# A change to a kernel

A Trainium2 kernel in raw Bass. Each change is traced through the code before it is run; then its result is given, and at the end why.

## The inputs

From the reference program:

~~~python
D_MODEL = 1024
BATCH = 1
SEQ = 1024
DEPTH = 1
EPS = 1e-6
POOL_WINDOWS = (2, 4, 8, 16)
POOL_GROUP = D_MODEL // 8
POOL_WIDTH = len(POOL_WINDOWS) * POOL_GROUP
DIL_PAIRS = ((128, 1), (512, 4), (2048, 16))
DIL_HEADS_PER_GROUP = 4
DIL_HEADS = len(DIL_PAIRS) * DIL_HEADS_PER_GROUP
DIL_HEAD_DIM = 64
DIL_QKV_WIDTH = DIL_HEADS * DIL_HEAD_DIM
DIL_OUT_WIDTH = DIL_HEADS_PER_GROUP * DIL_HEAD_DIM
REL_BUCKETS = 32
REL_MAX_DIST = 2048
SB_HEADS = 4
SB_HEAD_DIM = 128
SB_WIDTH = SB_HEADS * SB_HEAD_DIM
SB_BLOCK = 128
S5_WIDTH = D_MODEL // 2
S5_CH = 16
S5_GROUPS = S5_WIDTH // S5_CH
S5_STATE = 64
FFN_HIDDEN = ((8 * D_MODEL + 3 * 256 - 1) // (3 * 256)) * 256
N_BRANCHES = 4
IN_WIDTH = POOL_WIDTH + 3 * DIL_QKV_WIDTH + 3 * SB_WIDTH + S5_WIDTH
BRANCH_WIDTHS = (POOL_WIDTH, DIL_OUT_WIDTH, SB_WIDTH, S5_WIDTH)
BRANCH_WIDTH = sum(BRANCH_WIDTHS)
DN_HEAD_DIM = 128
DN_WIDTH = D_MODEL // 2
DN_HEADS = DN_WIDTH // DN_HEAD_DIM
SHORT_CONV = 4
GLA_VAL_DIM = 128
def setup_inputs(seed=0):
    out = dict(first_inputs(seed))
    for name, value in second_inputs(seed + 1).items():
        if name != "x":
            out[name + "_2"] = value
    return out
def setup_inputs(seed=0):
    import zlib
    import numpy as np
    out = dict(_drawn_inputs(seed))
    spreads = {}
    factors = {'pool_scale': 3.018,
     's5_a_re': 200.0,
     's5_a_im': 62.72,
     's5_log_dt': 64.0,
     's5_b_re': 64.0,
     's5_b_im': 64.0,
     's5_c_re': 64.0,
     's5_c_im': 64.0,
     'ffn_norm_g': 2.955}
    for name, (base, spread) in spreads.items():
        noise = np.random.default_rng([zlib.crc32(name.encode()), seed]).standard_normal(out[name].shape)
        drawn = base * np.exp(spread * noise) if base else spread * noise
        out[name] = jnp.asarray(drawn.astype(out[name].dtype))
    for name, factor in factors.items():
        out[name] = (out[name] * factor).astype(out[name].dtype)
    return out
~~~

## The kernel

This version passes the check below. Parts that the changes do not touch are left out, as marked.

~~~python
import math
import numpy as np
import concourse.bass as bass
from concourse import mybir
from concourse.alu_op_type import AluOpType as ALU
F32 = mybir.dt.float32
F32R = mybir.dt.float32r
I32 = mybir.dt.int32
ACT = mybir.ActivationFunctionType
AXX = mybir.AxisListType.X
T = 1024
NEG = -1.0e30
# ... lines 13 to 34 left out
def shape_constants():
# ... lines 36 to 48 left out
    c["scanm"] = np.broadcast_to((np.arange(T) % 64 != 0).astype(np.float32), (128, T))
    c["tpos"] = np.broadcast_to(np.arange(T, dtype=np.float32), (128, T))
# ... lines 51 to 82 left out
        for ft in fts:
            plan.append((name, ft, k0, kt))
    def merge(b, kt, beside=()):
        for ft in range(9):
# ... lines 87 to 133 left out
    return PLAN[i][0].endswith(("_s12", "_s34"))
def last_sums(i):
    for j in range(i + 1, min(i + 4, len(PLAN))):
        if PLAN[j][0].endswith("_s34"):
            return j
def used_part(i):
    if i + 2 < len(PLAN) and PLAN[i + 2][0].endswith("_s34"):
        return slice(4, 8)
    return slice(0, PLAN[i][3])
TB = 4 * T
# ... lines 144 to 161 stand in the diff
    "hidden": "f1_h f2_h",
    "silu": "f1_silu f2_silu f2_tap hn_m",
    "sums_pool": "w_sum t_sum sv_w sv_c22 t1_add",
    "seven_pe": "sv_1 sv_5 sv_7",
    "seven_act": "sv_p1 sv_p5 t_hi",
    "seven_dve": "sv_u2 sv_u3 sv_c11 sv_c21 sv_c12 t_lo",
    "dil_pe": "dil_s dil_t dil_o",
    "dil_act": "dil_q dil_k dil_v dil_e dil_p",
    "dil_dve": "dil_sb dil_m dil_oc dil_vt",
    "sb_pe": "sb_s sb_e sb_o",
# ... lines 172 to 186 left out
class Signals:
    def __init__(self, new):
        self.new, self.sems, self.now, self.value, self.written = new, {}, {}, {}, False
    def count(self, kind, which, by):
        name = SEMAPHORE.get(kind, kind)
        n = self.now[name] = self.now.get(name, 0) + by
# ... lines 193 to 200 left out
    def give(self, kind, *which):
        return self.count(kind, which, 1)
    def land(self, kind, *which):
        return self.count(kind, which, 16)
    def at(self, kind, which):
        return SEMAPHORE.get(kind, kind), self.value[kind, which] if self.written else 0
class Counted:
    def then_inc(self, *a):
        return self
    def activation(self, *a, **k):
        return self
# ... lines 212 to 217 left out
    def matmul(self, *a, **k):
        return self
# ... lines 220 to 223 left out
    def preload_act_table_set(self, *a, **k):
        return self
    def reciprocal(self, *a, **k):
        return self
    def scalar_tensor_tensor(self, *a, **k):
        return self
# ... lines 230 to 233 left out
    def tensor_scalar(self, *a, **k):
        return self
    def tensor_tensor(self, *a, **k):
        return self
# ... lines 238 to 241 left out
class Engine:
    def __init__(self, e, signals, own):
        self.e, self.signals, self.own, self.n, self.past, self.products = e, signals, own, 0, {}, 0
    def wait_ge(self, kind, *which):
        if (kind, which) == (self.own, (0,)):
            return
        name, value = self.signals.at(kind, which)
        if value > self.past.get(name, 0):
            self.e.wait_ge(self.signals.sems[name], value)
            self.past[name] = value
# ... lines 252 to 257 left out
    def next_product(self, name, ft, k0=0):
# ... lines 259 to 265 left out
    def take(self, pe, ring, name, *until):
        p = ring[0]
        ring.append(ring.pop(0))
        for x in self.read_by.get(p, ()):
            pe.wait_ge(*x)
        self.read_by[p] = until
        self.place[name] = p
        return self.aps[p]
    def of(self, name):
        return self.aps[self.place[name]]
def build(nc, A, out, scr, spill, bsc, hid):
    from contextlib import ExitStack
    ctx = ExitStack()
    with ctx:
        sig = Signals(lambda kind: ctx.enter_context(nc.semaphore(kind)))
        give, land = sig.give, sig.land
        named = [0]
        def mem(name, addr, shape, dt=F32):
            named[0] += 1
            h = nc.alloc_sbuf_tensor_at(f"{name}_{named[0]}", list(shape), dt, offset=addr)
            return h[tuple(slice(None) for _ in shape)]
        def tile(name, addr, dt=F32):
            return mem(name, addr, [128, T], dt)
        PS = ctx.enter_context(nc.psum_tensor("PS", [128, 8, 512], F32))
# ... lines 290 to 292 left out
        bank = Pairs(banks)
# ... lines 294 to 299 left out
        ones = mem("ones", base + 2752, [128, 128])
# ... lines 301 to 305 left out
        base0 = ring_at + 9 * TB
# ... lines 307 to 332 left out
        def weights_lo(dve, i):
            ks = used_part(i)
            dve.wait_ge("w_hi", i)
            dve.e.tensor_tensor(wlos[i % RING][:, ks, :], raws[i % RING][:, ks, :],
                                whis[i % RING][:, ks, :].bitcast(F32), ALU.subtract).then_inc(*give("w_lo", i))
        def begin_sp(sp, name, ft, k0=0):
# ... lines 339 to 342 left out
        def begin_act(act, name, ft, k0=0):
# ... lines 344 to 347 left out
        def begin_dve(dve, name, ft, k0=0):
# ... lines 349 to 353 left out
        half = [slice(0, 512), slice(512, 1024)]
# ... lines 355 to 357 left out
        def half_steps(pe, i, ps, xs, hf, order=None, done=True):
# ... lines 359 to 397 left out
        def inverse_root(act, dst, src, n, signal, tables=True):
            if tables:
                act.e.preload_act_table_set("natural_log_exp_and_others")
            act.wait_ge("c_eps")
            act.e.activation(dst, src, ACT.Ln, scale=1.0 / n, bias=epsc).then_inc(*give(signal[0] + "_ln", *signal[1:]))
            act.wait_ge(signal[0] + "_ln", *signal[1:])
            act.e.activation(dst, dst, ACT.Exp, scale=-0.5).then_inc(*give(*signal))
        def hi_of(act, dst, src, *signal):
            act.e.copy(dst, src).then_inc(*give(*signal))
        def lo_of(dve, dst, src, hi, *signal):
            dve.e.tensor_tensor(dst, src, hi.bitcast(F32), ALU.subtract).then_inc(*give(*signal))
# ... lines 409 to 416 left out
        X = mem("x", heap, [128, 8, T])
# ... lines 418 to 441 left out
        def input_pe(pe):
            total = psum.take(pe, [2], "x_ss", ("xn_rstd_ln", 1))
            pe.wait_ge("c_ones")
            for k in range(8):
                pe.wait_ge("x_sq", k, 0)
                pe.e.matmul(total[:, half[0]], ones, xtmp[k % 3][:, half[0]], start=(k == 0), stop=(k == 7)).then_inc(*give("x_ss", k, 0))
# ... lines 448 to 450 left out
            for k in range(8):
                next(steps[0])
                next(steps[1])
                if 3 <= k < 7:
                    pe.wait_ge("x_add", k - 3)
                    pe.e.matmul(total[:, half[1]], ones, squared[2 * k - 6], start=(k == 3), stop=(k == 6)).then_inc(*give("x_ss", k - 3, 1))
# ... lines 457 to 459 left out
            for g in range(2):
                pe.e.matmul(rows[0:4, 512 * g:512 * g + 384], relb[:, 4 * g:4 * g + 4], hot[:, 384 * g:384 * g + 384], start=True, stop=True).then_inc(*give("bias_mm", g))
            rows = psum.take(pe, [2], "bias2", ("bias_row", 2))
            pe.e.matmul(rows[0:4, 0:384], relb[:, 8:12], hot[:, 768:1152], start=True, stop=True).then_inc(*give("bias_mm", 2))
            drive([half_steps(pe, i, ps, XNH, 1) for i, ps in first])
        def input_act(act):
            act.e.preload_act_table_set("natural_log_exp_and_others")
            def square(k, hf):
                act.wait_ge(f"away{k}", "x", 1) if hf else act.wait_ge(f"lane{k}", "x")
                if k >= 3 and not hf:
                    act.wait_ge("x_ss", k - 3, 0)
                into = squared[k] if hf else xtmp[k % 3][:, half[0]]
                act.e.activation(into, X[:, k, half[hf]], ACT.Square).then_inc(*give("x_sq", k, hf))
            def root(hf):
                act.wait_ge("x_ss", 3 if hf else 7, hf)
# ... lines 475 to 494 left out
        def input_dve(dve):
            dve.e.memset(ones, 1.0).then_inc(*give("c_ones"))
# ... lines 497 to 503 left out
            for hf in range(2):
                dve.wait_ge("xn_rstd", hf)
                for k in range(8):
# ... lines 507 to 513 left out
                    if 2 <= k < 6 and not hf:
                        j = k - 2
                        dve.wait_ge("x_sq", 2 * j + 1, 1)
# ... lines 517 to 519 left out
            for g in range(3):
                dve.wait_ge("bias_mm", g)
# ... lines 522 to 677 left out
        for hf in range(2):
# ... lines 679 to 825 left out
        def s5_act(act):
# ... lines 827 to 845 left out
            for hf in range(2):
# ... lines 847 to 866 left out
                act.e.activation(work[0], work[3], ACT.Sin, scale=2 * math.pi).then_inc(*give("s5_sin", hf, 0))
                act.wait_ge("s5_turn", hf, 1)
                act.e.activation(work[1], work[4], ACT.Sin, scale=2 * math.pi).then_inc(*give("s5_sin", hf, 1))
# ... lines 870 to 895 left out
        def s5_dve(dve):
# ... lines 897 to 899 left out
            for hf in range(2):
# ... lines 901 to 913 left out
                dve.e.scalar_tensor_tensor(flat4(y), flat4(y), -1.0, flat4(cltmp), ALU.mult, ALU.subtract).then_inc(*give("s5_cl", hf))
            dve.wait_ge("s5_cl", 1)
            dve.wait_ge("bsc")
            for hf in range(2):
# ... lines 918 to 930 left out
                dve.e.tensor_tensor(wr, wr, wt, ALU.subtract).then_inc(*give("s5_w", hf, 0))
# ... lines 932 to 960 left out
                dve.e.tensor_tensor(Q, P, Q, ALU.subtract).then_inc(*give("s5_turn", hf, 0))
# ... lines 962 to 965 left out
                dve.e.tensor_tensor(R, P, R, ALU.subtract).then_inc(*give("s5_turn", hf, 1))
# ... lines 967 to 991 left out
                dve.e.tensor_tensor(H[0][:, :, 1:128], v8(P)[:, :, 0:127], v8(R)[:, :, 0:127], ALU.subtract).then_inc(*give("s5_h", hf, 0))
# ... lines 993 to 1019 left out
        def cond_sp(sp, j0):
            adr, _ = COND[j0]
            def load(i):
# ... lines 1023 to 1025 left out
                sp.e.dma_start(adr[i % 3], A["w_ada"][k, :, j * T:(j + 1) * T]).then_inc(*land(f"adr{i % 3}", j0, i))
# ... lines 1027 to 1035 left out
        def cond_dve(dve, j0):
            adr, ada = COND[j0]
            for i in range(16):
# ... lines 1039 to 1047 left out
                if k == 7:
# ... lines 1049 to 1051 left out
                    dve.wait_ge("ada_mm", j)
# ... lines 1053 to 1058 left out
        def cond_pe(pe, j0):
            _, ada = COND[j0]
            for i in range(16):
                yield
                j = j0 + i // 8
                if i % 8 == 7:
# ... lines 1065 to 1070 left out
                    ins.then_inc(*give("ada_mm", j))
# ... lines 1072 to 1172 left out
        def early_act(act, gates, into, clear, tables=None):
# ... lines 1174 to 1222 left out
        def pool_mix_pe(pe, g):
# ... lines 1224 to 1229 left out
            ins.then_inc(*give("pool_mm", g))
# ... lines 1231 to 1241 left out
        def pool_mix_act(act, g):
            src = window_tiles(g)[3]
            act.wait_ge("pool_mm", g)
            act.e.activation(src[:, PADW:], psum.of(f"pmix{g}"), ACT.Identity, scale=vec("pool_s", g)).then_inc(*give("pool_y", g))
            act.wait_ge("pool_y", g)
            hi_of(act, Y[0][:, g, :], src[:, PADW:], "yp_hi", g)
        def pool_dve(dve):
# ... lines 1249 to 1253 left out
            for g in range(4):
# ... lines 1255 to 1273 left out
                dve.e.tensor_tensor(dst[:, PADW:], dst[:, PADW:], u[:, PADW:], ALU.subtract).then_inc(*give("pool_m", g, 2))
# ... lines 1275 to 1464 left out
        def dil_dve(dve):
# ... lines 1466 to 1504 left out
            dve.wait_ge("ada_mm", 3)
# ... lines 1506 to 1577 left out
        def combine_dve(dve, beside):
# ... lines 1579 to 1587 left out
            for g in range(3):
                dve.e.tensor_tensor(dE[:, g, :, :], m[g], dM, ALU.subtract).then_inc(*give("comb_e", g))
# ... lines 1590 to 1713 left out
        def sb_act(act):
            def scores(u):
# ... lines 1716 to 1722 left out
                act.e.activation(t1[:, cs], t1[:, cs], ACT.Exp, scale=-1.0).then_inc(*act.step())
# ... lines 1724 to 1801 left out
        def sb_dve(dve):
# ... lines 1803 to 1807 left out
            def parts(u):
# ... lines 1809 to 1811 left out
                dve.e.tensor_tensor(lo[:, cs], t2[:, cs], hi[:, cs].bitcast(F32), ALU.subtract).then_inc(*give("sb_lo", n))
# ... lines 1813 to 1908 left out
        def out_act(act):
# ... lines 1910 to 1913 left out
            for ft in range(8):
# ... lines 1915 to 1918 left out
                act.e.activation(sq_tmp if ft else sq_acc, X2[:, ft, :], ACT.Square).then_inc(*give("sq", ft))
                act.e.activation(HN[ft][0], X2[:, ft, :], ACT.Identity, scale=vec("ffn_g", ft)).then_inc(*give("hn_hi", ft))
                if ft >= 2:
                    scaled_act(act, ft - 2)
        def scaled_act(act, ft):
            act.wait_ge("hn_lo", ft)
            act.wait_ge(f"away{ft}", "x1")
            act.e.activation(X2[:, ft, :], X2[:, ft, :], ACT.Identity, scale=vec("ffn_g", ft)).then_inc(*give("hn_m", ft))
        def out_dve(dve):
# ... lines 1928 to 1930 left out
            def add_square(ft):
                dve.wait_ge("sq", ft)
                dve.wait_ge("sq_add", ft - 1) if ft > 1 else dve.wait_ge("sq", 0)
                dve.e.tensor_tensor(sq_acc, sq_acc, sq_tmp, ALU.add).then_inc(*give("sq_add", ft))
            for ft in range(8):
# ... lines 1936 to 1943 left out
                dve.e.scalar_tensor_tensor(HN[ft][1], X2[:, ft, :], vec("ffn_g", ft), HN[ft][0].bitcast(F32), ALU.mult, ALU.subtract).then_inc(*give("hn_lo", ft))
            return lambda: add_square(7)
        FPAD = 2
        PARTS = [(c, sum(FFN_CUT[:c]), n) for c, n in enumerate(FFN_CUT)]
        LAST = len(PARTS) - 1
# ... lines 1949 to 1970 left out
        GUV = [tile("guv", tmp_at + 8320 + (2 + n) * TB) for n in range(2)]
# ... lines 1972 to 2057 left out
        def ffn_pool(pool, f):
# ... lines 2059 to 2067 left out
            pool.e.tensor_tensor(m["11"], m["12"], m["11"], ALU.subtract).then_inc(*give("t_sum", f, 1))
            blocks(4, 0)
            blocks(4, 1)
            pool.e.tensor_tensor(m["12"], m["22"], m["12"], ALU.subtract).then_inc(*give("t_sum", f, 3))
            pool.wait_ge("t_sum", f, 1)
            pool.e.tensor_tensor(m["22"], m["22"], m["11"], ALU.subtract).then_inc(*give("t_sum", f, 2))
            pool.wait_ge("t_sum", f, 2)
            pool.e.tensor_tensor(m["21"], m["21"], m["22"], ALU.subtract).then_inc(*give("t_sum", f, 4))
            plain = PLAIN[f - 1]
            for i in range(plain, 23):
                n = PAIR[f][min(i, 21)]
                a, b, s = (raws[(n + x) % RING] for x in range(3))
                if i < 22:
# ... lines 2081 to 2085 left out
                    pool.e.tensor_tensor(s[:, 4:8, :], s[:, 0:4, :], a[:, 0:4, :], ALU.subtract).then_inc(*give("w_sum", n + 2))
                if i > plain:
                    results_pool(pool, f, i - 1, FUV[(i - 1) % 2][:, half[1]] if f == 1 else GSG[1][:, FPAD + 512:])
                if i < 22:
                    pool.wait_ge("w_lo", n)
                    pool.e.tensor_tensor(a[:, 0:4, :], a[:, 0:4, :], b[:, 0:4, :], ALU.subtract).then_inc(*pool.step())
                    pool.wait_ge("w_sum", n + 2)
                    pool.e.tensor_tensor(a[:, 4:8, :], a[:, 4:8, :], s[:, 4:8, :], ALU.subtract).then_inc(*give("w_sum", n + 3))
# ... lines 2094 to 2101 left out
        def sum_lo(dve, f, j):
            dve.wait_ge("t_hi", f, j)
            dve.e.tensor_tensor(TF[j][1], SUMS[f][SUM_AT[j]], TF[j][0].bitcast(F32), ALU.subtract).then_inc(*give("t_lo", f, j))
# ... lines 2105 to 2216 left out
        def ffn1_act(act):
# ... lines 2218 to 2225 left out
            act.wait_ge("f1_ss")
# ... lines 2227 to 2248 left out
            for c, k0, n in PARTS:
                for ft in range(16 if c == LAST else 8):
# ... lines 2251 to 2254 left out
                    if c == LAST:
# ... lines 2256 to 2258 left out
                        act.wait_ge("f1_x", LAST, k, hf)
# ... lines 2260 to 2263 left out
                        act.e.activation((tail_tmp if k else tail_sq)[:, half[hf]], X2[:, k, half[hf]], ACT.Square).then_inc(*give("t1_sq", k, hf))
        def tail_pool(pool):
            for hf in range(2):
                t = tail_sq[:, half[hf]]
                for k in range(1, 8):
                    pool.wait_ge("t1_sq", k, hf)
                    pool.wait_ge("t1_add", k - 1, hf) if k > 1 else pool.wait_ge("t1_sq", 0, hf)
                    pool.e.tensor_tensor(t, t, tail_tmp[:, half[hf]], ALU.add).then_inc(*give("t1_add", k, hf))
        def ffn1_dve(dve, before_root):
# ... lines 2273 to 2312 left out
            for c, k0, n in PARTS[:LAST]:
# ... lines 2314 to 2322 left out
            c, k0, n = PARTS[LAST]
            for hf in range(2):
                x, t = X2[:, :, half[hf]], tail_sum[hf]
                for ft in range(8):
# ... lines 2327 to 2330 left out
                    dve.wait_ge("f1_x", LAST - 1, ft)
                    dve.e.tensor_tensor(x[:, ft, :], psum.of(j)[:, half[hf]], x[:, ft, :], ALU.add).then_inc(*give("f1_x", LAST, ft, hf))
                    dve.wait_ge("f1_x", LAST, ft, hf)
# ... lines 2334 to 2343 left out
        def ffn2_pe(pe):
# ... lines 2345 to 2356 left out
                product(pe, dense, "w_up2", 22 + i, WHOLE2, ("f2_raw", 1, i))
            as_banks()
            for i in range(PLAIN[1], 22):
                seven_pe(pe, 2, i)
            as_pairs()
            for c in range(LAST):
                down_pe(pe, 2, c)
            hs = hidden_of(2, LAST)
            for ft in range(8):
                down_half(pe, 2, ft, 0, hs)
# ... lines 2367 to 2372 stand in the diff
            drive([half_steps(pe, i, ps, [(hi, lo, (ready, ready)) for hi, lo, ready in hs], hf)])
        def tap(act, v, i):
            ft = 22 * v + i
            if i:
                act.wait_ge("f2_h", i - 1)
            act.e.activation(GCB[v], GSG[v][:, FPAD:], ACT.Identity, scale=vec("fconv", 88 + ft), bias=vec("fconv_b", ft)).then_inc(*give("f2_tap", v, i))
        def ffn2_act(act):
            _, _, ga, ba = COMB[1]
            def silu(i):
                act.wait_ge("f2_conv", 0, i)
# ... lines 2383 to 2386 left out
            for n, (i, v) in enumerate(plain):
# ... lines 2388 to 2399 left out
                if v == 0 and i >= 2:
                    hidden_hi(act, 2, i - 1, GUV[(i - 1) % 2])
# ... lines 2402 to 2406 left out
                if i == 1 and v:
                    hidden_hi(act, 2, i - 1, GUV[(i - 1) % 2])
            for i in range(PLAIN[1], 22):
# ... lines 2410 to 2419 left out
                hidden_hi(act, 2, i - 1, GUV[(i - 1) % 2])
# ... lines 2421 to 2423 left out
            for c, k0, n in PARTS:
                for ft in range(16 if c == LAST else 8):
                    begin_act(act, "w_down2", ft % 8, k0)
                    if c == 0:
                        if ft == 0:
                            act.wait_ge("sv_c12", 2, 21)
                            act.wait_ge("sv_c22", 2, 21)
                            tap(act, 0, 21)
                            tap(act, 1, 21)
                            silu(21)
                            hidden_hi(act, 2, 21, GUV[1])
                        act.wait_ge(f"away{ft}", "in", 2)
# ... lines 2436 to 2441 stand in the diff
                dve.wait_ge("f2_tap", v, i)
                dve.e.scalar_tensor_tensor(dst, raw[:, 1:T + 1], vec("fconv", 44 + ft), dst, ALU.mult, ALU.add).then_inc(*dve.step())
                dve.wait_ge(*dve.last)
                dve.e.scalar_tensor_tensor(dst, raw[:, 0:T], vec("fconv", ft), dst, ALU.mult, ALU.add).then_inc(*give("f2_conv", v, i))
            def times(i):
                if i >= 2:
                    dve.wait_ge("f2_lo", i - 2)
                dve.wait_ge("f2_conv", 1, i)
                dve.wait_ge("f2_silu", i)
                dve.e.tensor_tensor(GUV[i % 2], GCB[0], GCB[1], ALU.mult).then_inc(*give("f2_h", i))
# ... lines 2452 to 2456 left out
            for n, (i, v) in enumerate(plain):
# ... lines 2458 to 2467 left out
                if (i == 1 and v) or (i >= 2 and not v):
                    hidden_lo(dve, 2, i - 1, GUV[(i - 1) % 2])
            for i in range(PLAIN[1], 22):
# ... lines 2471 to 2479 left out
                hidden_lo(dve, 2, i - 1, GUV[(i - 1) % 2])
# ... lines 2481 to 2484 left out
            for c, k0, n in PARTS[:LAST]:
                for ft in range(8):
                    j = begin_dve(dve, "w_down2", ft, k0)
                    if c == 0 and ft == 0:
                        conv(0, 21)
                        conv(1, 21)
                        times(21)
                        hidden_lo(dve, 2, 21, GUV[1])
                    dve.wait_ge("prod", j)
                    dve.wait_ge("f2_x", c - 1, ft) if c else dve.wait_ge("res", ft)
                    dve.e.scalar_tensor_tensor(X1[:, ft, :], psum.of(j), gt_f(ft), X1[:, ft, :], ALU.mult, ALU.add).then_inc(*give("f2_x", c, ft))
            c, k0, n = PARTS[LAST]
            for hf in range(2):
                x, t = X1[:, :, half[hf]], GUV[0][:, half[hf]]
                for ft in range(8):
# ... lines 2500 to 2509 stand in the diff
                        else:
                            dve.wait_ge("t2_sum", ft - 1, hf)
                            dve.e.tensor_tensor(t, t, x[:, ft, :], ALU.add).then_inc(*give("t2_sum", ft, hf))
        X1 = X2
        sh_a, sc_a, gt_a, sh_f, sc_f, gt_f = (lambda k, o=o, n=1: mod[:, o + k:o + k + n] for o in (0, 8, 16, 24, 32, 40))
        COMB = [[comb[:, 32 * n + 8 * j:32 * n + 8 * j + 8] for j in range(4)] for n in range(2)]
        HX1 = [(XH[0][:, k, :], XH[1][:, k, :], (("ln0_lo", k, 0), ("ln0_lo", k, 1))) for k in range(8)]
        HX = [(hi, lo, ready[1]) for hi, lo, ready in HX1]
        HX2 = [(XH[0][:, k, :], XH[1][:, k, :], (("ln1_lo", k, 0), ("ln1_lo", k, 1))) for k in range(8)]
        WHOLE2 = [(hi, lo, ready[1]) for hi, lo, ready in HX2]
        sm = tile("sm", y_at)
        ltmp = [None] + [[tile("ltmp", at + n * TB) for n in range(4)] for at in (y_at + 6 * TB, base0)]
        lmu = [None] + [tile("lmu", at) for at in (y_at + 4 * TB, base0 + 4 * TB)]
        lrstd = [None] + [tile("lrstd", at) for at in (y_at + 5 * TB, base0 + 5 * TB)]
# ... lines 2524 to 2534 left out
        def ln_sum_pe(pe, ln, hf, total, ready):
            ps = bank.take(pe, [6], f"{ln}_s{hf}", (f"{ln}_mu", hf))
            pe.wait_ge(*ready, hf)
            pe.e.matmul(ps, ones, total[:, half[hf]], start=True, stop=True).then_inc(*give(f"{ln}_s", hf))
        def ln_square_pe(pe, ln, k, hf):
            if k == 0:
                bank.take(pe, [7], f"{ln}_ss{hf}", (f"{ln}_root_ln", hf))
            pe.wait_ge(f"{ln}_sq", k, hf)
            pe.e.matmul(bank.of(f"{ln}_ss{hf}"), ones, ltmp[int(ln[2])][k % 4][:, half[hf]], start=(k == 0), stop=(k == 7)).then_inc(*give(f"{ln}_ss", k, hf))
        def ln_square_act(act, ln, k, hf, X):
            act.wait_ge(f"{ln}_c", k, hf)
            if k >= 4:
                act.wait_ge(f"{ln}_ss", k - 4, hf)
            act.e.activation(ltmp[int(ln[2])][k % 4][:, half[hf]], X[:, k, half[hf]], ACT.Square).then_inc(*give(f"{ln}_sq", k, hf))
        def ln_root_act(act, ln, hf, dst):
            act.e.preload_act_table_set("natural_log_exp_and_others")
            act.wait_ge(f"{ln}_ss", 7, hf)
            inverse_root(act, dst[:, half[hf]], bank.of(f"{ln}_ss{hf}"), T, (f"{ln}_root", hf), tables=False)
        def ln_mu_dve(dve, ln, hf, mu):
            dve.wait_ge(f"{ln}_s", hf)
            dve.e.tensor_scalar(mu[:, half[hf]], bank.of(f"{ln}_s{hf}"), 1.0 / T, None, ALU.mult).then_inc(*give(f"{ln}_mu", hf))
            dve.wait_ge(f"{ln}_mu", hf)
        def ln_centre_dve(dve, ln, k, hf, mu, X, *ready):
            dve.wait_ge(*ready, k, hf)
            x = X[:, k, half[hf]]
            dve.e.tensor_tensor(x, x, mu[:, half[hf]], ALU.subtract).then_inc(*give(f"{ln}_c", k, hf))
# ... lines 2561 to 2566 left out
        def modulated(k, hf):
            return X1[:, k, half[0]] if hf == 0 else MB[:, k, :]
        def ln_last_act(act, ln, k, hf, X):
            x = X[:, k, half[hf]]
            act.wait_ge(f"{ln}_x", k, hf)
            if ln == "ln2":
                act.e.activation(x, x, ACT.Identity, scale=vec("ln2_g", k), bias=vec("ln2_b", k)).then_inc(*give("xo", k, hf))
# ... lines 2574 to 2577 left out
            act.e.activation(modulated(k, hf), x, ACT.Identity, scale=gs[:, k:k + 1], bias=bs[:, k:k + 1]).then_inc(*give(f"{ln}_m", k, hf))
# ... lines 2579 to 2583 left out
        def ln_first_pe(pe, ln, slot, total, ready):
            if slot == 0:
                ln_sum_pe(pe, ln, 0, total, ready)
            elif slot in (1, 2):
                for k in range(4 * slot - 4, 4 * slot):
                    ln_square_pe(pe, ln, k, 0)
        def ln_first_act(act, ln, slot, rstd, X):
            if slot in (1, 2):
                for k in range(4 * slot - 4, 4 * slot):
                    ln_square_act(act, ln, k, 0, X)
            elif slot == 3:
                ln_root_act(act, ln, 0, rstd)
            for k in SCALED.get(slot - 1, ()):
                ln_last_act(act, ln, k, 0, X)
        def ln_first_dve(dve, ln, slot, mu, rstd, X, *ready):
            if slot == 1:
                ln_mu_dve(dve, ln, 0, mu)
            if slot in (1, 2):
                for k in range(4 * slot - 4, 4 * slot):
                    ln_centre_dve(dve, ln, k, 0, mu, X, *ready)
            for k in SCALED.get(slot, ()):
                ln_scale_dve(dve, ln, k, 0, rstd, X)
            if ln == "ln1":
                for k in SCALED.get(slot - 2, ()):
                    ln_lo_dve(dve, ln, k, 0)
        L0 = [between[2:9], [mem("l0", y_at + TB + n * TB // 2, [128, 512]) for n in range(7)]]
        def ln0_sum_pe(pe, hf):
            ps = bank.take(pe, [7], f"ln0_s{hf}", ("ln0_mu", hf))
            pe.wait_ge("t1_sum", 7, hf)
            pe.e.matmul(ps, ones, tail_sum[hf], start=True, stop=True).then_inc(*give("ln0_s", hf))
        def ln0_rfin_pe(pe, hf):
            ps = bank.take(pe, [6], f"rfin{hf}", ("rfin_ln", hf))
            pe.wait_ge("t1_add", 7, hf)
            pe.e.matmul(ps, ones, tail_sq[:, half[hf]], start=True, stop=True).then_inc(*give("rfin_ss", hf))
        def ln0_square_pe(pe, k, hf):
            if k == 0:
                bank.take(pe, [7], f"ln0_ss{hf}", ("ln0_w", hf))
            pe.wait_ge("ln0_sq", k, hf)
            pe.e.matmul(bank.of(f"ln0_ss{hf}"), ones, L0[hf][k % 4], start=(k == 0), stop=(k == 7)).then_inc(*give("ln0_ss", k, hf))
        def ln0_rfin_act(act, hf):
            act.e.preload_act_table_set("natural_log_exp_and_others")
            act.wait_ge("rfin_ss", hf)
            inverse_root(act, L0[hf][6], bank.of(f"rfin{hf}"), T, ("rfin", hf), tables=False)
        def ln0_square_act(act, k, hf):
            act.wait_ge("ln0_c", k, hf)
            if k >= 4:
                act.wait_ge("ln0_ss", k - 4, hf)
            act.e.activation(L0[hf][k % 4], X2[:, k, half[hf]], ACT.Square).then_inc(*give("ln0_sq", k, hf))
        def ln0_root_act(act, hf):
            act.e.preload_act_table_set("natural_log_exp_and_others")
            act.wait_ge("ln0_w", hf)
            inverse_root(act, L0[hf][5], L0[hf][5], T, ("ln0_root", hf), tables=False)
        def ln0_last_act(act, k, hf):
# ... lines 2637 to 2642 left out
            act.e.activation(t, X2[:, k, half[hf]], ACT.Identity, scale=gs[:, k:k + 1], bias=bs[:, k:k + 1]).then_inc(*give("ln0_m", k, hf))
            act.wait_ge("ln0_m", k, hf)
            hi_of(act, XH[0][:, k, half[hf]], t, "ln0_hi", k, hf)
        def ln0_mu_dve(dve, hf):
            dve.wait_ge("ln0_s", hf)
            dve.e.tensor_scalar(L0[hf][4], bank.of(f"ln0_s{hf}"), 1.0 / T, None, ALU.mult).then_inc(*give("ln0_mu", hf))
            dve.wait_ge("ln0_mu", hf)
        def ln0_centre_dve(dve, k, hf):
            dve.wait_ge("f1_x", LAST, k, hf)
            x = X2[:, k, half[hf]]
            dve.e.scalar_tensor_tensor(x, x, vec("fin_g", k), L0[hf][4], ALU.mult, ALU.subtract).then_inc(*give("ln0_c", k, hf))
        def ln0_var_dve(dve, hf):
            m, w, rf = L0[hf][4:7]
            dve.wait_ge("rfin", hf)
            dve.wait_ge("ln0_c", 7, hf)
            dve.e.tensor_tensor(m, rf, rf, ALU.mult).then_inc(*dve.step())
            dve.wait_ge(*dve.last)
            dve.wait_ge("ln0_ss", 7, hf)
            dve.e.tensor_tensor(w, bank.of(f"ln0_ss{hf}"), m, ALU.mult).then_inc(*give("ln0_w", hf))
# ... lines 2662 to 2666 left out
        def ln0_scale_dve(dve, k, hf):
            x = X2[:, k, half[hf]]
            dve.wait_ge("ln0_sq", k, hf)
# ... lines 2670 to 2757 left out
        for kind, ft in PROJ:
# ... lines 2759 to 2795 left out
        def gla_steps(eng, gla, slot, skip=()):
# ... lines 2797 to 2804 left out
        def gla_pe(pe, hp, step):
# ... lines 2806 to 2858 left out
            elif step == "root":
                for hh, ring in enumerate(([3], dense)):
                    f = 4 + 2 * hp + hh
                    ps = psum.take(pe, ring, f"gn{f}", ("gn_root_ln", f, 0))
                    pe.wait_ge("gn_sq", f, 0)
                    sum_over_partitions(pe, ps, GR[hp][hh], True, True, "gn_ss", f, 0)
        def gla_act(act, hp, step):
            b, tA, tB = gb_[hp], gA[hp], gB[hp]
            if step == "gate":
# ... lines 2868 to 2875 left out
                act.e.activation(tB, tB, ACT.Exp, scale=-1.0).then_inc(*act.step())
                act.wait_ge(*act.last)
                act.e.activation(tB, tB, ACT.Ln, bias=1.0).then_inc(*give("gl_l", hp))
            elif step == "exp":
# ... lines 2880 to 2884 left out
                act.e.activation(b, b, ACT.Exp, scale=-1.0).then_inc(*give("gl_e", hp, 2))
# ... lines 2886 to 2897 left out
            elif step == "sq":
                for hh in range(2):
                    act.wait_ge("gl_oc", hp, hh)
                    act.e.activation(GR[hp][hh], GO[hp][hh], ACT.Square).then_inc(*give("gn_sq", 4 + 2 * hp + hh, 0))
            elif step == "root":
                act.e.preload_act_table_set("natural_log_exp_and_others")
                for hh in range(2):
                    f = 4 + 2 * hp + hh
                    act.wait_ge("gn_ss", f, 0)
# ... lines 2907 to 2912 left out
        def gla_dve(dve, hp, step):
# ... lines 2914 to 2930 left out
            if step == "sum":
# ... lines 2932 to 2934 left out
                dve.e.scalar_tensor_tensor(tA, tA, 0.0, tB, ALU.min, ALU.subtract).then_inc(*dve.step())
# ... lines 2936 to 2944 left out
                dve.e.tensor_tensor(tB.rearrange("p (c t) -> p c t", t=64), bl.unsqueeze(2).to_broadcast([128, 16, 64]), b3,
                                    ALU.subtract).then_inc(*give("gl_d", hp))
# ... lines 2947 to 3039 left out
        def proj_pe(pe):
# ... lines 3041 to 3051 left out
            def decays():
# ... lines 3053 to 3055 left out
                pe.e.matmul(ps[:, 0:32], upper, fl(la), start=True, stop=True).then_inc(*give("G_mm", 0))
                ps = psum.take(pe, dense, "gl", ("gl",), ("kl_sum",))
                pe.e.matmul(ps[:, 0:32], ones, fl(la), start=True, stop=True).then_inc(*give("G_mm", 1))
            def unit(ft):
                ps = psum.take(pe, dense, f"u{ft}", ("unit_root_ln", ft))
                pe.wait_ge("unit_sq", ft)
                sum_over_partitions(pe, ps, work_tile("sq", ft), True, True, "unit_ss", ft)
# ... lines 3063 to 3103 left out
        def proj_act(act):
            later = []
            puts = iter(range(8))
            def put():
                _, _, ga, ba = COMB[0]
                k = next(puts, None)
                if k is not None:
                    act.wait_ge("ln0_lo", k, 1)
                    act.e.activation(X2[:, k, :], X2[:, k, :], ACT.Identity, scale=ga[:, k:k + 1], bias=ba[:, k:k + 1]).then_inc(*give("put", k))
# ... lines 3113 to 3119 left out
            def gates():
# ... lines 3121 to 3127 left out
                act.e.activation(t1_, t1_, ACT.Exp, scale=-1.0).then_inc(*act.step())
# ... lines 3129 to 3131 left out
            def decays():
                act.e.preload_act_table_set("natural_log_exp_and_others")
                act.wait_ge("G_mm", 1)
# ... lines 3135 to 3146 left out
            def unit(ft):
                work_free(act, "sq", ft)
                act.wait_ge("conv_silu", ft)
                act.e.activation(work_tile("sq", ft), proj_dst(ft), ACT.Square).then_inc(*give("unit_sq", ft))
                def rest():
                    act.e.preload_act_table_set("natural_log_exp_and_others")
                    act.wait_ge("unit_ss", ft)
                    inverse_root(act, work_tile("sq", ft), psum.of(f"u{ft}"), 1, ("unit_root", ft), tables=False)
# ... lines 3155 to 3193 left out
        def proj_dve(dve):
# ... lines 3195 to 3214 left out
            def decays():
                dve.wait_ge("G_mm", 0)
# ... lines 3217 to 3220 left out
                dve.e.tensor_tensor(fl(kl), psum.of("gl")[:, 0:32], fl(G), ALU.subtract).then_inc(*give("kl_sum"))
# ... lines 3222 to 3238 left out
            def unit(ft):
                dve.wait_ge("unit_root", ft)
                dst = proj_dst(ft)
                dve.e.scalar_tensor_tensor(dst, dst, 128.0 ** -0.5 if ft < 4 else 1.0, work_tile("sq", ft), ALU.mult, ALU.mult).then_inc(*give("unit", ft))
# ... lines 3243 to 3365 left out
        def prep_dve(dve, b, wb, before):
# ... lines 3367 to 3412 left out
            for l in range(1, 7):
# ... lines 3414 to 3419 left out
                dve.e.tensor_tensor(Zb, Zb, bank.of(f"b2{b}{l}"), ALU.subtract).then_inc(*give("pp_z", b, l))
# ... lines 3421 to 3447 left out
        def norm_pe(pe, ring, f, hf):
            ps = bank.take(pe, ring, f"gn{f}{hf}", ("gn_root_ln", f, hf))
            pe.wait_ge("gn_sq", f, hf)
            pe.e.matmul(ps, ones, nrm[f][hf], start=True, stop=True).then_inc(*give("gn_ss", f, hf))
        def squares(act, f, hf):
            act.wait_ge("od", 4 * hf + 3, f)
            act.wait_ge("rd", 3, f) if hf == 0 else act.wait_ge("rc_o", 7, f)
            act.e.activation(nrm[f][hf], od_half(f, hf), ACT.Square).then_inc(*give("gn_sq", f, hf))
        def root(act, f, hf):
            act.wait_ge("gn_ss", f, hf)
# ... lines 3458 to 3467 left out
        def normed(dve, f, hf):
            dve.wait_ge("gn_z", f, hf)
            dve.wait_ge("gn_root", f, hf)
            dve.wait_ge("gn_sq", f, hf)
# ... lines 3472 to 3547 left out
                            dve.e.tensor_copy(Sn, p3).then_inc(*give("S", 1, h))
# ... lines 3549 to 3551 left out
                            dve.e.scalar_tensor_tensor(Sn, St_[h][c % 2], gl[:, c, h:h + 1], p3, ALU.mult, ALU.add).then_inc(*give("S", c + 1, h))
# ... lines 3553 to 3562 left out
        def delta_pe(pe):
# ... lines 3564 to 3566 left out
            def rest(s):
# ... lines 3568 to 3597 left out
        def delta_act(act):
            act.e.preload_act_table_set("natural_log_exp_and_others")
            def rest(s):
# ... lines 3601 to 3628 left out
        def delta_dve(dve):
            def rest(s):
# ... lines 3631 to 3651 left out
            delta_steps([chained(lanes[n], then[n]) for n in range(4)], chunk_dve(dve), rest)
# ... lines 3653 to 3672 left out
        def o_sp(sp):
            for k in range(8):
# ... lines 3675 to 3679 left out
                sp.e.dma_start(X1[:, k, :], spill[:, k, :]).then_inc(*land(f"lane{k}", "back"))
            for ft in range(16):
                begin_sp(sp, "w_o", ft % 8)
                for k in SCALED.get(ft - 8, ()):
# ... lines 3684 to 3700 left out
        def o_act(act):
            for ft in range(3, 16):
                begin_act(act, "w_o", ft % 8)
                if ft >= 8:
                    ln_first_act(act, "ln1", ft - 8, lrstd[1], X1)
        def o_tile(dve, i, ft, hf):
            x, t = X1[:, :, half[hf]], sum1[:, half[hf]]
# ... lines 3708 to 3716 left out
        def o_dve(dve):
            for ft in range(3, 16):
                i = begin_dve(dve, "w_o", ft % 8)
                if ft >= 8:
                    ln_first_dve(dve, "ln1", ft - 8, lmu[1], lrstd[1], X1, "x1")
# ... lines 3722 to 3724 left out
        def ln1_second_pe(pe):
            yield
            ln_sum_pe(pe, "ln1", 1, sum1, ("sum1", 7))
            for _ in range(4):
                yield
            for k in range(8):
                ln_square_pe(pe, "ln1", k, 1)
                if k % 2:
                    yield
        def ln1_second_act(act):
            for k in range(8):
                ln_square_act(act, "ln1", k, 1, X1)
            ln_root_act(act, "ln1", 1, lrstd[1])
            for k in range(8):
                ln_last_act(act, "ln1", k, 1, X1)
        def ln1_second_dve(dve):
            ln_mu_dve(dve, "ln1", 1, lmu[1])
            for k in range(8):
                ln_centre_dve(dve, "ln1", k, 1, lmu[1], X1, "x1")
            for k in range(9):
                if k < 8:
# ... lines 3746 to 3766 stand in the diff
                for k in range(8):
                    sp.wait_ge("xo", k, hf)
                    sp.e.dma_start(out[:, k, half[hf]], X1[:, k, half[hf]]).then_inc(*land(f"lane{k}", "out", hf))
            for k in range(8):
                sp.wait_ge(f"lane{k}", "out", 1)
        def tensor(pe):
            input_pe(pe)
            s5_pe(pe)
            merge_pe(pe, 3, YS5, beside=cond_pe(pe, 0))
            pool_pe(pe)
# ... lines 3777 to 3852 left out
        bank.read_by, bank.place = {}, {}
# ... lines 3854 to 3860 left out
def layouts(i):
# ... lines 3862 to 3866 left out
    def cols(v):
        v = v.reshape(-1, 128)
        return v.T
    d = {"xT": f(a["x"][0].T.reshape(8, 128, T).transpose(1, 0, 2))}
# ... lines 3871 to 3922 left out
~~~

## The check

Each version is built for the chip and then run in the instruction-level simulator with its race detector on. The run must end, and the outputs must be finite and agree with the reference within bounds. A version can fail by a data race, a semaphore race, a deadlock, NaN or inf, wrong values, a read of memory that it has not written, or a refusal by the build. The simulator fills memory that was never written with NaN and refuses most reads of bytes that still belong to an earlier tile. The race detector takes semaphore waits and drains, with what follows from them, as order. Queue order serves between TensorE's matmuls and transposes, except in the row-tile case below; on another engine it does not order a compute instruction's write after an earlier compute instruction's read, whatever the distance. It also counts as data races, when nothing orders them, two engines on one PSUM bank and 32-partition quadrant, reads included; two matmuls from different row tiles of one tiling mode into one bank and quadrant; and two Pool instructions in which different Q7 cores both read or both write the same 16 partitions, the cores being counted from each operand's start partition. A wait on an engine's compute instruction covers its earlier compute instructions. Most reads of SBUF or PSUM bytes last written under another tensor's name are refused, padding included.

## Change 1, to the kernel above

~~~diff
--- before.py
+++ after.py
@@ -144,18 +144,18 @@
 SHARED = {
     "parts_hi": "xn_hi gx_hi ys5_hi yp_hi yd_hi ysb_hi mx_hi hn_hi f1_hi ln0_hi ox_hi ln1_hi f2_hi",
     "parts_lo": "xn_lo gx_lo ys5_lo yp_lo yd_lo ysb_lo mx_lo hn_lo f1_lo ln0_lo ox_lo ln1_lo f2_lo",
-    "pe_sums": "x_ss f1_ss rfin_ss ln0_s ln0_ss ln1_s ln1_ss ln2_s ln2_ss gn_ss unit_ss ada_mm bias_mm pool_mm G_mm",
+    "pe_sums": "x_ss f1_ss rfin_ss ln0_s ln0_ss ln1_s ln1_ss ln2_s ln2_ss ln2_total gn_ss unit_ss ada_mm bias_mm pool_mm G_mm",
     "pe_turned": "s5_ut s5_wt s5_yt yd_t dil_vT sb_vT abt_t tok kt_t gl_kT",
     "act_roots": "xn_rstd_ln xn_rstd f1_root_ln f1_root rfin_ln rfin ln0_root_ln ln0_root ln1_root_ln ln1_root ln2_root_ln ln2_root "
                  "gn_root_ln gn_root unit_root_ln unit_root",
-    "act_squares": "x_sq sq t1_sq ln0_sq ln1_sq ln2_sq gn_sq unit_sq",
+    "act_squares": "x_sq sq t1_sq ln0_sq ln1_sq ln2_sq ln2_mu_sq gn_sq unit_sq",
     "act_gates": "beta na la_soft gl kl eG_exp",
     "dve_gates": "abt la_raw la G kl_sum eG cmb",
     "s5_act": "s5_ua s5_ug s5_wT s5_ks s5_sin s5_yc s5_u",
     "s5_dve": "s5_w s5_cl s5_turn s5_rot s5_h s5_hz s5_yu",
     "s5_pe": "s5_kmm s5_bu s5_y",
     "ln_x": "ln0_x ln1_x ln2_x",
-    "ln_dve": "ln0_c ln1_c ln2_c ln0_mu ln1_mu ln2_mu ln0_w",
+    "ln_dve": "ln0_c ln1_c ln2_c ln0_mu ln1_mu ln2_mu ln2_rest ln2_sum ln2_d ln2_var ln0_w",
     "ln_m": "ln0_m ln1_m",
     "sums_x": "x2 f1_x x1 f2_x",
     "sums_dve": "x_add sq_add t1_sum sum1 t2_sum",
@@ -2367,6 +2367,8 @@
             for ft in range(8):
                 down_half(pe, 2, ft, 1, hs)
                 ln_first_pe(pe, "ln2", ft, GUV[0], ("t2_sum", 7))
+                if ft == SHIFT:
+                    ln_sum_pe(pe, "ln2", 1, GUV[0], ("t2_sum", SHIFT - 1))
         def down_half(pe, f, ft, hf, hs):
             c, k0, n = PARTS[LAST]
             i, ps = opened(pe, dense, DOWN[f], ft, (f"f{f}_x", LAST, ft, hf), k0=k0)
@@ -2436,6 +2438,8 @@
                         act.e.activation(X1[:, ft, :], X1[:, ft, :], ACT.Identity, scale=ga[:, ft:ft + 1], bias=ba[:, ft:ft + 1]).then_inc(*give("res", ft))
                     if ft >= 8:
                         ln_first_act(act, "ln2", ft - 8, lrstd[2], X1)
+                        for k in SHIFTED.get(ft - 8, ()):
+                            ln2_square_act(act, k)
         def ffn2_dve(dve):
             def conv(v, i):
                 ft, raw, dst = 22 * v + i, GSG[v], GCB[v]
@@ -2500,10 +2504,11 @@
                     j = begin_dve(dve, "w_down2", ft, k0)
                     if hf:
                         ln_first_dve(dve, "ln2", ft, lmu[2], lrstd[2], X1, "f2_x", LAST)
+                        ln2_shift_dve(dve, ft)
                     dve.wait_ge("prod", j)
                     dve.wait_ge("f2_x", LAST - 1, ft)
                     dve.e.scalar_tensor_tensor(x[:, ft, :], psum.of(j)[:, half[hf]], gt_f(ft), x[:, ft, :], ALU.mult, ALU.add).then_inc(*give("f2_x", LAST, ft, hf))
-                    if ft:
+                    if ft and not (hf and ft >= SHIFT):
                         dve.wait_ge("f2_x", LAST, ft, hf)
                         if ft == 1:
                             dve.e.tensor_tensor(t, x[:, 0, :], x[:, 1, :], ALU.add).then_inc(*give("t2_sum", 1, hf))
@@ -3746,21 +3751,69 @@
                     ln_scale_dve(dve, "ln1", k, 1, lrstd[1], X1)
                 if k:
                     ln_lo_dve(dve, "ln1", k - 1, 1)
+        SHIFT = 4
+        SHIFTED = {5: range(0, 5), 6: range(5, 6), 7: range(6, 7)}
+        var = lrstd[2][:, half[1]]
+        mu_sq = mem("musq", base0 + 6 * TB, [128, 512])
+        def ln2_square(k):
+            return ltmp[2][k % 4][:, half[1 - k // 4]]
+        def ln2_square_act(act, k):
+            act.wait_ge("ln2_c", k, 1)
+            act.e.activation(ln2_square(k), X1[:, k, half[1]], ACT.Square).then_inc(*give("ln2_sq", k, 1))
+        def ln2_shift_dve(dve, slot):
+            total, rest = ln2_square(0), GUV[0][:, half[1]]
+            if slot == SHIFT + 1:
+                dve.wait_ge("ln2_s", 1)
+                dve.e.tensor_scalar(lmu[2][:, half[1]], bank.of("ln2_s1"), 1.0 / (128 * SHIFT), None, ALU.mult).then_inc(*give("ln2_mu", 1))
+                dve.wait_ge("ln2_mu", 1)
+            for k in SHIFTED.get(slot, ()):
+                ln_centre_dve(dve, "ln2", k, 1, lmu[2], X1, "f2_x", LAST)
+            for k in {6: range(1, 5), 7: range(5, 7)}.get(slot, ()):
+                dve.wait_ge("ln2_sq", k, 1)
+                dve.wait_ge("ln2_sum", k - 1) if k > 1 else dve.wait_ge("ln2_sq", 0, 1)
+                dve.e.tensor_tensor(total, total, ln2_square(k), ALU.add).then_inc(*give("ln2_sum", k))
+            if slot == 7:
+                for k in (5, 6):
+                    dve.wait_ge("ln2_c", k, 1)
+                    dve.wait_ge("ln2_rest", k - 1) if k > 5 else dve.wait_ge("ln2_c", 4, 1)
+                    dve.e.tensor_tensor(rest, rest if k > 5 else X1[:, 4, half[1]], X1[:, k, half[1]], ALU.add).then_inc(*give("ln2_rest", k))
         def ln2_pe(pe):
-            ln_sum_pe(pe, "ln2", 1, GUV[0], ("t2_sum", 7))
-            for k in range(8):
-                ln_square_pe(pe, "ln2", k, 1)
+            total, rest = ln2_square(0), GUV[0][:, half[1]]
+            s = bank.take(pe, [6], "ln2_s2", ("ln2_d",))
+            pe.wait_ge("ln2_rest", 6)
+            pe.e.matmul(s, ones, rest, start=True, stop=False).then_inc(*give("ln2_total", 0))
+            pe.wait_ge("ln2_c", 7, 1)
+            pe.e.matmul(s, ones, X1[:, 7, half[1]], start=False, stop=True).then_inc(*give("ln2_s", 2))
+            ss = bank.take(pe, [7], "ln2_ss1", ("ln2_var",))
+            pe.wait_ge("ln2_sum", 6)
+            pe.e.matmul(ss, ones, total, start=True, stop=False).then_inc(*give("ln2_total", 1))
+            pe.wait_ge("ln2_sq", 7, 1)
+            pe.e.matmul(ss, ones, ln2_square(7), start=False, stop=True).then_inc(*give("ln2_ss", 7, 1))
         def ln2_act(act):
-            for k in range(8):
-                ln_square_act(act, "ln2", k, 1, X1)
-            ln_root_act(act, "ln2", 1, lrstd[2])
+            ln2_square_act(act, 7)
+            act.wait_ge("ln2_s", 2)
+            act.e.activation(mu_sq, bank.of("ln2_s2"), ACT.Square, scale=1.0 / T).then_inc(*give("ln2_mu_sq"))
+            act.e.preload_act_table_set("natural_log_exp_and_others")
+            act.wait_ge("ln2_var")
+            inverse_root(act, var, var, 1, ("ln2_root", 1), tables=False)
             for k in range(8):
                 ln_last_act(act, "ln2", k, 1, X1)
         def ln2_dve(dve):
-            ln_mu_dve(dve, "ln2", 1, lmu[2])
+            d = lmu[2][:, half[0]]
+            ln_centre_dve(dve, "ln2", 7, 1, lmu[2], X1, "f2_x", LAST)
+            dve.wait_ge("ln2_s", 2)
+            dve.e.tensor_scalar(d, bank.of("ln2_s2"), 1.0 / T, None, ALU.mult).then_inc(*give("ln2_d"))
+            dve.wait_ge("ln2_d")
             for k in range(8):
-                ln_centre_dve(dve, "ln2", k, 1, lmu[2], X1, "f2_x", LAST)
+                if k == 6:
+                    dve.wait_ge("ln2_mu_sq")
+                    dve.wait_ge("ln2_ss", 7, 1)
+                    dve.e.scalar_tensor_tensor(var, bank.of("ln2_ss1"), 1.0 / T, mu_sq, ALU.mult, ALU.subtract).then_inc(*give("ln2_var"))
+                x = X1[:, k, half[1]]
+                dve.wait_ge("ln2_sq", k, 1)
+                dve.e.tensor_tensor(x, x, d, ALU.subtract).then_inc(*give("ln2_d", k))
             for k in range(8):
+                dve.wait_ge("ln2_d", k)
                 ln_scale_dve(dve, "ln2", k, 1, lrstd[2], X1)
         def ln2_sp(sp):
             for hf in range(2):
~~~

### Trace

1. Hunks in order.
- `SHARED`: `ln2_total` joins `pe_sums`; `ln2_mu_sq` joins `act_squares`; `ln2_rest ln2_sum ln2_d ln2_var` join `ln_dve`.
- `ffn2_pe`: at `ft == SHIFT` (4), a matmul of `GUV[0][:, half[1]]` into bank 6 as `ln2_s1`, waiting on `("t2_sum", 3, 1)`.
- `ffn2_act`: `ln2_square_act` for k in `SHIFTED` at slots 5, 6, 7; writes `ltmp[2]`.
- `ffn2_dve`: calls `ln2_shift_dve` for hf 1; `t2_sum` for hf 1 stops at ft 3.
- New helpers: `var` = `lrstd[2][:, half[1]]`, `mu_sq` at `base0 + 6 * TB`, `ln2_square(k)`, `ln2_shift_dve`.
- `ln2_pe`: bank 6 as `ln2_s2`, bank 7 as `ln2_ss1`, two matmuls each.
- `ln2_act`: reads `bank.of("ln2_s2")` into `mu_sq`, root on `var`.
- `ln2_dve`: reads `bank.of("ln2_s2")` into `d` = `lmu[2][:, half[0]]`, writes `var`, subtracts `d`.

2. Semaphore groups. `ln2_total` is given only by PE, `ln2_mu_sq` only by ACT, and the four `ln_dve` names only by DVE. Each shared semaphore keeps a single incrementing engine, so a wait value is met by one sequence of increments. `give("ln2_d")` and `give("ln2_d", k)` have keys `()` and `(k,)`, which are distinct entries of `value`.

3. Arithmetic. The shift is m0 = sum of tiles 0..3 over 128·4 = 512 features, matching `1.0 / (128 * SHIFT)`; `t` holds x0+x1+x2+x3 after `t2_sum` 3. The centred tiles 0..3 sum to zero over features, so the remaining mean is the sum of centred tiles 4..7 over T. `rest` = c4+c5 (k=5), then +c6 (k=6), and PE adds c7: `d` = that / 1024. `var` = Σc²/T − d², where `mu_sq` = Square(s·1/T) = d². `inverse_root(..., 1, ...)` uses scale 1.0 and adds eps. The values are those of a layer norm.

4. Bank 6, `ln2_s1`. The take waits on the previous entry `("ln2_mu", 0)`, given at DVE slot 1 after its read of `ln2_s0`. The matmul then waits `("t2_sum", 3, 1)`, given at DVE ft 3. DVE reads the bank at slot 5 behind `dve.wait_ge("ln2_s", 1)`. No cycle arises: DVE ft 3 needs only `prod` of ft 3, which PE issues before this matmul.

5. Buffers of `ln2_square(k)`. k=0..3 map to `ltmp[2][k][:, half[1]]`; k=4..7 map to `ltmp[2][k-4][:, half[0]]`. Do the k≥4 writes overtake PE's hf 0 reads of those halves (`ln2_ss` 4..7, 0)? On ACT, `ln_root_act` at slot 3 runs `act.wait_ge("ln2_ss", 7, 0)`, before slot 5; that wait covers the earlier matmuls. The `half[1]` parts were first written in this phase by ACT after `ln2_c` in the old code as well, now earlier; the older users of `base0` are in lines left out.

6. `total` chain on DVE. Slot 6: k=1 waits `ln2_sq` 1 and 0, k=2..4 wait `ln2_sq` k and `ln2_sum` k−1. Slot 7: k=5, 6. ACT squares k=5 at its slot 6 after `ln2_c` 5, which DVE gives at slot 6 before the sums; k=6 at ACT slot 7 after `ln2_c` 6, given at DVE slot 7 before the sum that waits on it. What `begin_act` waits on is left out. PE reads `total` after `("ln2_sum", 6)`.

7. `rest` overwrites `GUV[0][:, half[1]]`, read by PE for `ln2_s1`. DVE waited `("ln2_s", 1)` at slot 5, and its own `t2_sum` 3 write precedes that matmul; write after read is closed by that wait. The reads of `X1[:, 4..6, half[1]]` wait on `ln2_c` 4, 5, 6.

8. Centring. `ln_centre_dve` waits `("f2_x", LAST, k, 1)` for k ≤ slot−1, given by DVE in earlier trips. The earlier `t2_sum` reads of tiles 0..3 are covered through `ln2_s` 1. k=7 is centred in `ln2_dve` after `f2_x` 7.

9. Bank 6, `ln2_s2`, the two readers. PE's last write gives `("ln2_s", 2)`. ACT: `act.wait_ge("ln2_s", 2)` then `activation(mu_sq, bank.of("ln2_s2"), ACT.Square, ...)`. DVE: `dve.wait_ge("ln2_s", 2)` then `tensor_scalar(d, bank.of("ln2_s2"), ...)`. Both read all 128 partitions by 512 columns of bank 6. Is either ordered behind the other? ACT's waits before its read are `("ln2_c", 7, 1)` in `ln2_square_act` and `("ln2_s", 2)`. `ln2_c` 7 is a DVE instruction issued before the `d` read, so it does not cover it; although `ln2_d` shares the `ln_dve` semaphore, its count is one higher than the value waited on. ACT's next wait on DVE is `ln2_var`, after its read. Among DVE's waits before its read are `f2_x`, slot 7's `ln2_sq` 6, its last one on ACT, and `("ln2_s", 2)`; its wait on `ln2_mu_sq` sits at `k == 6`, six subtractions after the read. The `("ln2_d",)` in `bank.take` only binds the next PE taker. The Trainium skill's page "PSUM — Partial Sum Buffer" states that ScalarE and VectorE reading one bank and quadrant together collide, reads against reads included, and the check counts this as a data race. Both reads are released by the same increment, with no order between them on any schedule.

10. Bank 7, `ln2_ss1`. The take waits `("ln2_root_ln", 0)`, ACT's read of `ln2_ss0`. DVE alone reads it, after `("ln2_ss", 7, 1)`. Banks 6 and 7 are separate accumulation groups, each with `start=True` on its first matmul.

11. `d` in `lmu[2][:, half[0]]`: its old readers are the hf 0 centres on DVE, slots 1 and 2. `ln_scale_dve` is left out; independently, ACT waited `ln2_c` 7,0 before later squares that DVE waits on (`ln2_sq` 6,1), which orders the write.

12. `x − d` writes. Tile k waits `ln2_sq` k,1 for ACT's read. Tiles 4..6 were read by the `rest` adds and tile 7 by PE; `("ln2_s", 2)` covers both. `mu_sq` is written by ACT under its own name before DVE reads it behind `ln2_mu_sq`; earlier users of `base0 + 6 * TB` are left out. `var` is read by ACT after `ln2_var`. Each new DVE instruction takes at most one PSUM tensor input, and all operands are fp32.

13. Weighing. The semaphore groups stay single-engine, the arithmetic is right, no wait cycle shows in the printed lines, and the SBUF reuses close on quoted waits, except against the older users of `base0` and `base0 + 6 * TB`, which are in lines left out. The one open fault is step 9: ACT and DVE read PSUM bank 6 after the same `("ln2_s", 2)` signal with nothing between them, certain whatever the schedule. The version is expected to fail with a PSUM bank conflict reported as a data race.

Verdict before the run: it fails with a data race (chance of passing: 4 in 100).

### Result

The version failed with a data race.

~~~text
PsumBankConflict: PSUM bank conflict (core 0): Activation READ(PS) and the earlier DVE READ(PS) both use PSUM bank 6, partitions 0-31, and nothing orders them: the earlier instruction is DVE instruction #2386 and engine Activation is only synchronized with DVE instructions through #2385.
Prior Instruction I-25868 : DVE TensorScalarPtr wait:S[pe_sums]>=98 out=[dt.float32@lmu_233_281_set:[[1024, 128], [1, 512]]] in=[dt.float32@PS_set+3072:[[4096, 128], [1, 512]], 0.0009765625] op0=AluOpType.mult reverse0=False op1=AluOpType.bypass reverse1=False apply_transpose=False is_tensor_scalar_addr=False is_scalar_tensor_tensor=False is_tensor_tensor_scan=False negate_second_output=False  update:S[ln_dve]++1
Current Instruction I-20618 : ACT Activation wait:S[pe_sums]>=98 out=[dt.float32@musq_370_418_set:[[512, 128], [1, 512]]] in=[dt.float32@PS_set+3072:[[4096, 128], [1, 512]], 0, 0.0009765625, 0] func=ActivationFunctionType.Square  update:S[act_squares]++1
~~~

## Trying a fix

Step 9 found it: DVE #2386, `TensorScalarPtr` into `lmu_233`, and the ACT Square into `musq_370` both wait only `S[pe_sums]>=98`; ACT is synchronized through DVE #2385. The square can instead be taken from `d` in SBUF, so that bank 6 keeps one reader.

~~~diff
--- before.py
+++ after.py
@@ -3792,6 +3792,6 @@
         def ln2_act(act):
             ln2_square_act(act, 7)
-            act.wait_ge("ln2_s", 2)
-            act.e.activation(mu_sq, bank.of("ln2_s2"), ACT.Square, scale=1.0 / T).then_inc(*give("ln2_mu_sq"))
+            act.wait_ge("ln2_d")
+            act.e.activation(mu_sq, lmu[2][:, half[0]], ACT.Square).then_inc(*give("ln2_mu_sq"))
             act.e.preload_act_table_set("natural_log_exp_and_others")
             act.wait_ge("ln2_var")
~~~

ACT no longer touches bank 6, and its wait on `ln2_d` orders its read of `d` after DVE's write. `d` already holds the sum over T, so its plain square is the same quantity. DVE gives `ln2_d` before it waits on `ln2_mu_sq` at `k == 6`, so no cycle forms. Nothing later printed overwrites `d`. The remaining risk is a second fault in the earlier uses of `base0`, in lines left out, which the first stop may have hidden. Chance of passing: 87 in 100.

The patched version passed the check.

The pass confirms that the reader conflict on bank 6 is gone and that no second fault shows in the simulator; the patched version was not run on a chip. The patch cures the fault: DVE alone reads `ln2_s2`, and `mu_sq` is still d². It gives up the overlap of ACT's square with DVE's write of `d`, and keeps the rest of the change.

## Why change 1 failed

The rule that decides the case stands in the check and in the Trainium skill's page "PSUM — Partial Sum Buffer": two engines on one bank and 32-partition quadrant collide, reads against reads included. Before the change the second-half sum in bank 6 had one reader, `ln_mu_dve`, and ACT took nothing from that bank there.

By that page, overlapping reads on trn2 raise `PSUM_COLLISION` and mostly return wrong data; both reads are released by one increment, so a chip is exposed too (not run).

The trace in hindsight. The two-reader step, step 9, decided it: it named both instructions, the bank and the shared wait, and saw that ACT's `ln2_c` 7 wait stops one DVE instruction short of the read.

Steps 4, 5, 6, 11 and 12 rested partly on left-out lines: `begin_dve` (step 4's claim that DVE at ft 3 needs only `prod` is false by the printed lines: that trip also waits on `("f2_x", LAST - 1, ft)` and on DVE's own `f2_x` and `t2_sum`, and first runs `begin_dve` and slot 3 of `ln_first_dve`, whose waits are partly left out), `SCALED`, earlier users of `base0` and `base0 + 6 * TB`, `begin_act`, `ln_scale_dve`. The patched version leaves those writes in place and replaces one wait and, behind it, the square's operand and scale, so that the `mu_sq` write now stands behind `ln2_d`; its simulator run shows no race, deadlock or stale read there, and the shifted-mean arithmetic of step 3 agrees with the reference within the check's bounds. That run settles nothing about the chip.

To carry over. When a change lets two engines access one PSUM bank and 32-partition quadrant, reads included, check that one access waits on the other, or move one engine to an SBUF copy behind the copy's signal; a common wait on the matmul's signal orders neither reader against the other.
